# A change to a kernel

A Trainium2 kernel in raw Bass for eight cores. Each change is traced through the code before it is run; then its result is given, and at the end why.

## The inputs

From the reference program:

~~~python
D_MODEL = 1024
BATCH = 8
SEQ = 8192
DEPTH = 2
ATTN_WIDTH = D_MODEL // 2
HGRN_WIDTH = D_MODEL - ATTN_WIDTH
HEAD_DIM = 64
N_ATTN_HEADS = ATTN_WIDTH // HEAD_DIM
HGRN_EXPAND = 128
N_HGRN_HEADS = HGRN_WIDTH // HGRN_EXPAND
HGRN_HEAD_DIM = HGRN_WIDTH // N_HGRN_HEADS
DILATED_CONFIGS = ((128, 1), (512, 4), (2048, 16))
ATTN_BLOCK = 128
ROPE_THETA = 500000.0
ROPE_DIM = HEAD_DIM // 4
HGRN_CHUNK = 64
D_FF = 2816
FFN_RES_WEIGHT = 0.5
DEEPNORM_ALPHA = (2 * DEPTH) ** 0.25
DEEPNORM_BETA = (8 * DEPTH) ** -0.25
LN_EPS = 1e-5
RMS_EPS = 1e-6
N_SUBLAYERS = 3
IN_SPLITS = [int(s) for s in np.cumsum([ATTN_WIDTH] * 3 + [HGRN_WIDTH] * 3)]
IN_COLS = 3 * ATTN_WIDTH + 4 * HGRN_WIDTH
kernel_name = 'hybrid_dilated_attn_hgrn2_macaron'
def setup_inputs(seed: int = 0) -> dict:
    key = jax.random.key(seed)
    ks = jax.random.split(key, 16)
    nrm = jax.random.normal
    x = nrm(ks[0], (BATCH, SEQ, D_MODEL), jnp.float32)
    c = nrm(ks[1], (BATCH, D_MODEL), jnp.float32)
    positions = jnp.broadcast_to(jnp.arange(SEQ, dtype=jnp.int32)[None, :], (BATCH, SEQ))
    ln_g = 1.0 + 0.02 * nrm(ks[2], (DEPTH, N_SUBLAYERS, D_MODEL), jnp.float32)
    ln_b = 0.02 * nrm(ks[3], (DEPTH, N_SUBLAYERS, D_MODEL), jnp.float32)
    ada_w = nrm(ks[4], (DEPTH, D_MODEL, N_SUBLAYERS * 3 * D_MODEL), jnp.float32) * (0.1 * D_MODEL ** -0.5)
    ada_b = 0.02 * nrm(ks[5], (DEPTH, N_SUBLAYERS * 3 * D_MODEL), jnp.float32)
    ffn1_w_in = nrm(ks[6], (DEPTH, D_MODEL, 2 * D_FF), jnp.float32) * D_MODEL ** -0.5
    ffn1_w_out = nrm(ks[7], (DEPTH, D_FF, D_MODEL), jnp.float32) * (D_FF ** -0.5 * DEEPNORM_BETA)
    ffn2_w_in = nrm(ks[8], (DEPTH, D_MODEL, 2 * D_FF), jnp.float32) * D_MODEL ** -0.5
    ffn2_w_out = nrm(ks[9], (DEPTH, D_FF, D_MODEL), jnp.float32) * (D_FF ** -0.5 * DEEPNORM_BETA)
    mix_w_in = nrm(ks[10], (DEPTH, D_MODEL, IN_COLS), jnp.float32) * D_MODEL ** -0.5
    mix_w_out = nrm(ks[11], (DEPTH, D_MODEL, D_MODEL), jnp.float32) * (D_MODEL ** -0.5 * DEEPNORM_BETA)
    hgrn_norm_w = 1.0 + 0.02 * nrm(ks[12], (DEPTH, HGRN_WIDTH), jnp.float32)
    hgrn_lb_logits = 0.5 * nrm(ks[13], (DEPTH, HGRN_WIDTH), jnp.float32)
    return {'x': x, 'c': c, 'positions': positions, 'ln_g': ln_g, 'ln_b': ln_b,
            'ada_w': ada_w, 'ada_b': ada_b,
            'ffn1_w_in': ffn1_w_in, 'ffn1_w_out': ffn1_w_out,
            'ffn2_w_in': ffn2_w_in, 'ffn2_w_out': ffn2_w_out,
            'mix_w_in': mix_w_in, 'mix_w_out': mix_w_out,
            'hgrn_norm_w': hgrn_norm_w, 'hgrn_lb_logits': hgrn_lb_logits}
~~~

## The kernel

This version passes the check below. Parts that the changes do not touch are left out, as marked.

~~~python
import math
from contextlib import ExitStack
import numpy as np
import concourse.bass as bass
import concourse.mybir as mybir
from concourse.bass_utils import run_bass_kernel_spmd
F32 = mybir.dt.float32
BF16 = mybir.dt.bfloat16
I32 = mybir.dt.int32
AF = mybir.ActivationFunctionType
ALU = mybir.AluOpType
D = 1024
NCH = 8
DEPTH = 2
DFF = 2816
NHC = DFF // 128
# ... lines 17 to 22 left out
V_LNG = 144
V_LNB = 192
V_C = 240
V_NW = 248
V_LB = 256
NVEC = 264
# ... lines 29 to 33 left out
class Tracker:
    def __init__(self, nc, es):
        self.nc = nc
        self.es = es
# ... lines 38 to 40 left out
        self.engs = {"pe": nc.tensor, "act": nc.scalar, "dve": nc.vector, "pool": nc.gpsimd, "sp": nc.sync}
        for n in self.engs:
            self.sems[n] = es.enter_context(nc.semaphore("s_" + n))
            self.cnt[n] = 0
            self.seen[n] = {}
        self.dsems = {}
        self.alias = {}
    def dsem(self, name, soft=False):
        if name not in self.alias:
            key = "%s%d" % ("g" if soft else "q", len(self.alias))
            self.alias[name] = key
            if key not in self.dsems:
                self.dsems[key] = [self.es.enter_context(self.nc.semaphore("d_" + key)), 0]
# ... lines 54 to 57 left out
    def wait(self, en, tok):
        if tok is None:
            return
        if isinstance(tok, list):
            for t in tok:
                self.wait(en, t)
            return
        key, sem, val = tok
        if self.seen[en].get(key, 0) >= val:
            return
        self.engs[en].wait_ge(sem, val)
        self.seen[en][key] = val
    def op(self, en, deps, inst_fn):
        self.wait(en, deps)
        inst = inst_fn(self.engs[en])
        self.cnt[en] += 1
        inst.then_inc(self.sems[en], 1)
        return ("e_" + en, self.sems[en], self.cnt[en])
    def last(self, en):
        if self.cnt[en] == 0:
            return None
        return ("e_" + en, self.sems[en], self.cnt[en])
    def dma(self, en, deps, dname, out, in_):
        self.wait(en, deps)
        d = self.dsem(dname, en == "pool")
        self.engs[en].dma_start(out=out, in_=in_).then_inc(d[0], 16)
# ... lines 84 to 89 left out
    def barrier(self):
        toks = self.all_tokens()
        for en in self.engs:
            self.wait(en, toks)
        self.alias = {}
class Buf:
    def __init__(self, t):
        self.t = t
        self.w = {}
        self.r = {}
def _deps(reads, writes, deps, en=None):
# ... lines 101 to 117 left out
def opb(tr, en, reads, writes, fn, deps=None):
    tok = tr.op(en, _deps(reads, writes, deps, en), fn)
    _mark(tok, reads, writes)
    return tok
def dmab(tr, en, dname, reads, writes, out, in_, deps=None):
    tok = tr.dma(en, _deps(reads, writes, deps), dname, out, in_)
    _mark(tok, reads, writes)
    return tok
# ... lines 126 to 133 left out
def weave(gb, nb, ga, na):
    done = 0
    for i in range(nb):
        next(gb)
        while ga is not None and done * nb < (i + 1) * na:
            next(ga)
            done += 1
    for g in (ga, gb):
        if g is not None:
            for _ in g:
                pass
class Builder:
    def __init__(self, S, layers=DEPTH, debug_outs=(), stop_after=None):
        self.S = S
        self.layers = layers
        self.debug_outs = debug_outs
        self.stop_after = stop_after
    def sb(self, es, name, shape, dt):
        self.uid = getattr(self, "uid", 0) + 1
        return es.enter_context(self.nc.sbuf_tensor("sb%d_%s" % (self.uid, name), shape, dt))
    def ps(self, es, name, shape, dt=F32):
        self.uid = getattr(self, "uid", 0) + 1
        return es.enter_context(self.nc.psum_tensor("ps%d_%s" % (self.uid, name), shape, dt))
    def build(self):
        S = self.S
# ... lines 159 to 170 left out
        self.w_mix_in = dt_("mix_w_in", [DEPTH, D, IN_COLS], F32, kind="ExternalInput").ap()
        self.w_mix_out = dt_("mix_w_out", [DEPTH, D, D], F32, kind="ExternalInput").ap()
        self.out = dt_("out", [S, D], F32, kind="ExternalOutput").ap()
        def scratch(name, shape, dt):
            kind = "ExternalOutput" if name in self.debug_outs else "Internal"
            return dt_(name, shape, dt, kind=kind).ap()
        self.xT = [scratch("xT0", [D, S], F32), scratch("xT1", [D, S], F32)]
# ... lines 178 to 183 stand in the diff
            self.tr = Tracker(nc, es)
            self.setup(es)
            self.run_phases()
            self.tr.barrier()
        return nc
    def setup(self, es):
        nc, tr = self.nc, self.tr
# ... lines 191 to 197 left out
        self.vecs = self.sb(es, "vecs", [128, NVEC], F32)
        self.ada = self.sb(es, "ada", [128, DEPTH * 72], F32)
        self.msc = self.sb(es, "msc", [128, DEPTH * 72], F32)
# ... lines 201 to 206 stand in the diff
        t0 = tr.dma("sp", None, "setup_c", cst[:], self.consts_in)
        tok = tr.op("dve", t0, lambda e: e.tensor_copy(out=self.ident_f[:], in_=cst[:, 0:128]))
        tokb = tr.op("dve", tok, lambda e: e.tensor_copy(out=self.ident_b[:], in_=cst[:, 0:128]))
# ... lines 210 to 218 left out
        with ExitStack() as es2:
            vraw = self.sb(es2, "vraw", [128, 3, 128], F32)
            pst = self.ps(es2, "pst", [128, 512], F32)
# ... lines 222 to 233 left out
            tv = tr.op("dve", tp, lambda e: e.tensor_copy(out=self.vecs[:], in_=pst[:, 0:NVEC]))
# ... lines 235 to 252 left out
            ta = tr.op("dve", [tm, tv], lambda e: e.tensor_tensor(
                out=self.ada[:, 0:n], in0=psa[:, 0:n], in1=self.vecs[:, V_ADAB:V_ADAB + n], op=ALU.add))
            tlast = ta
            for l in range(self.layers):
                for sub in range(3):
                    base = l * 72 + sub * 24
                    rw = 1.0 if sub == 1 else 0.5
                    t1 = tr.op("dve", ta, lambda e: e.tensor_copy(out=self.msc[:, base:base + 8], in_=self.ada[:, base:base + 8]))
                    t2 = tr.op("dve", ta, lambda e: e.tensor_scalar(
                        out=self.msc[:, base + 8:base + 16], in0=self.ada[:, base + 8:base + 16],
                        scalar1=1.0, scalar2=None, op0=ALU.add))
# ... lines 264 to 275 stand in the diff
        d = self.nc.dram_tensor("dbg_" + name, list(shape), dt, kind="ExternalOutput").ap()
        self.tr.dma("sp", self.tr.all_tokens(), "dbg", d, ap)
# ... lines 278 to 298 left out
    def transpose_in(self):
        nc, tr, S = self.nc, self.tr, self.S
        with ExitStack() as es:
# ... lines 302 to 308 left out
            for it in range(S // 512):
# ... lines 310 to 313 left out
                for c in range(NCH):
# ... lines 315 to 320 left out
                    eng = "act" if c % 2 == 0 else "dve"
# ... lines 322 to 333 left out
        nc, tr, S = self.nc, self.tr, self.S
# ... lines 335 to 369 left out
    def rope_setup(self):
        nc, tr, S = self.nc, self.tr, self.S
        CW = min(2048, S)
        PI = math.pi
        with ExitStack() as es:
# ... lines 375 to 378 left out
            cK = Buf(None)
# ... lines 380 to 382 left out
            for i in range(S // CW):
# ... lines 384 to 388 left out
                C1 = 6.28125
                C2 = 2 * PI - C1
# ... lines 391 to 410 left out
            t4 = tr.op("dve", t3, lambda e: e.tensor_scalar(
                out=self.oml[:], in0=self.lbv[:], scalar1=-1.0, scalar2=1.0, op0=ALU.mult, op1=ALU.add))
            t5 = tr.op("dve", t3, lambda e: e.tensor_scalar(
                out=self.omn[:], in0=self.lbv[:], scalar1=-1.0, scalar2=None, op0=ALU.add))
            self.lb_tok = [t3, t4, t5]
            tr.barrier()
    def attn(self, l):
        nc, tr, S = self.nc, self.tr, self.S
        NSEG = S // 2048
        NIT = NSEG * 4
        with ExitStack() as es:
            B = lambda name, shape, dt: Buf(self.sb(es, name, shape, dt))
            P = lambda name, shape, dt=F32: Buf(self.ps(es, name, shape, dt))
            cK = Buf(None)
            cK.w = {t[0]: t for t in self.const_tok}
            wq = [B("a_wq%d" % k, [128, 1792], BF16) for k in range(NCH)]
            ht = [B("a_ht%d" % i, [128, NCH, 512], BF16) for i in range(4)]
            hv = B("a_hv", [128, NCH, 512], BF16)
# ... lines 429 to 440 left out
            acc = [B("a_ac%d" % h, [128, 2048], F32) for h in range(2)]
            rD = [B("a_rD%d" % i, [128, 512], F32) for i in range(2)]
            ao = B("a_ao", [128, 2048], BF16)
            pp = [P("a_pp%d" % i, [128, 512]) for i in range(2)]
            pss = [P("a_ps%d" % i, [128, 2, 512]) for i in range(2)]
            pn = [P("a_pn%d" % i, [128, 512]) for i in range(2)]
# ... lines 447 to 453 left out
            def load_h(s_, jl):
                t0 = s_ * 2048 + jl * 512
                dmab(tr, "sp", "a_lh%d" % jl, [], [ht[jl]], ht[jl].t[:],
                     self.hT[:, t0:t0 + 512].rearrange("(k p) t -> p k t", p=128))
# ... lines 458 to 466 left out
            def pre(n):
                s_, jl = divmod(n, 4)
# ... lines 469 to 593 left out
            def phaseB(i_):
# ... lines 595 to 659 left out
                def pv(o, blks, pt, has, first):
                    for h in range(2):
                        nd = pn[h]
                        for x, b in enumerate(blks):
# ... lines 664 to 670 left out
                            for cp in cps:
                                vb, vap = vsrc(o, b, cp)
# ... lines 673 to 680 left out
                def norm(T):
                    cols = slice(T * 512, (T + 1) * 512)
                    rd = rD[nxt("rD", 2)]
                    for h in range(2):
                        num = slice(h * 64, (h + 1) * 64)
                        den = slice((1 - h) * 64, (2 - h) * 64)
                        opb(tr, "act", [acc[h]], [rd], lambda e: e.activation(
                            out=rd.t[num, :].rearrange("p (r m) -> p r m", r=16), in_=quarter(acc[h], T)[den], func=AF.Ln))
# ... lines 689 to 695 stand in the diff
                if i_ == 0:
                    ld16(0, 0)
                    ld16(0, 1)
                ctx = scores(*units[0])
                for ui, (o, blks) in enumerate(units):
# ... lines 701 to 716 left out
                    nctx = scores(*units[ui + 1]) if ui + 1 < NU else None
                    yield
# ... lines 719 to 727 stand in the diff
                            av = quarter(acc[h], T)
                            opb(tr, "dve", [pn[h]], [acc[h]], lambda e: e.tensor_tensor(
                                out=av, in0=pn[h].t[:].rearrange("p (r m) -> p r m", r=16), in1=av, op=ALU.add))
                        norm(T)
                    ctx = nctx
                    yield
# ... lines 734 to 748 left out
            for n in range(4):
                for _ in pre(n):
                    pass
            for _ in phaseA(0):
                pass
            for i_ in range(NIT):
                ga, na = (phaseA(i_ + 1), 16 + (12 if i_ + 5 < NIT else 0)) if i_ + 1 < NIT else (None, 0)
                weave(phaseB(i_), 2 * NU, ga, na)
            tr.barrier()
    def mixer_out(self, l, src, dst):
        nc, tr, S = self.nc, self.tr, self.S
        T = 512
# ... lines 761 to 768 stand in the diff
        nwc = lambda h: self.vecs[:, V_NW + l * 4 + h:V_NW + l * 4 + h + 1]
        with ExitStack() as es:
            B = lambda name, shape, dt: Buf(self.sb(es, name, shape, dt))
            P = lambda name, shape, dt=F32: Buf(self.ps(es, name, shape, dt))
            cK = Buf(None)
            cK.w = {t[0]: t for t in self.const_tok + self.lb_tok + self.setup_tok}
            wh = [B("h_w%d" % i, [128, NCH, 512], BF16) for i in range(4)]
            wo = [B("h_wo%d" % i, [128, 2, D], BF16) for i in range(4)]
            ht = [B("h_ht%d" % i, [128, NCH, T], BF16) for i in range(2)]
            qs = [B("h_q%d" % h, [128, T], F32) for h in range(4)]
# ... lines 779 to 784 left out
            SG = [[B("h_SG%d%d" % (h, i), [128, T], BF16) for i in range(2)] for h in range(4)]
            VV = [[B("h_VV%d%d" % (c, i), [128, 512], BF16) for i in range(2)] for c in range(4)]
            sm = B("h_sm", [128, 4, 8], F32)
            ex = [B("h_ex%d" % i, [128, 4, 8], F32) for i in range(2)]
            W = B("h_W", [128, 512], F32)
# ... lines 790 to 796 stand in the diff
            ma = [B("h_ma%d" % i, [128, 4, T], BF16) for i in range(2)]
            xt = [[B("h_x%d%d" % (i, c), [128, T], F32) for c in range(NCH)] for i in range(2)]
            zb = [B("h_zb%d" % i, [128, T], BF16) for i in range(2)]
            zq = [B("h_zq%d" % i, [128, T], BF16) for i in range(2)]
            mean = B("h_mean", [128, T], F32)
            rstd = B("h_rstd", [128, T], F32)
            msq = rstd
# ... lines 804 to 807 left out
            psA = P("h_pA", [128, 512])
            psO = P("h_pO", [128, 512])
            psS = P("h_pS", [128, 512])
            psy = P("h_py", [128, 512])
            pst = [P("h_pt%d" % i, [128, 512]) for i in range(2)]
            cnt = {}
            def nxt(k, n):
# ... lines 815 to 821 stand in the diff
                    t = tr.dtok("h_w%d%d" % (g, hf))
                    wh[g].w[t[0]] = t
            for i in (2, 3, 0, 1):
                dmab(tr, "pool", "h_wo%d" % i, [], [wo[i]], wo[i].t[:],
# ... lines 826 to 835 left out
            def load_h(j):
                if j < NT:
                    b = j % 2
                    dmab(tr, "sp", "h_lh%d" % b, [], [ht[b]], ht[b].t[:],
                         self.hT[:, j * T:(j + 1) * T].rearrange("(k p) t -> p k t", p=128))
# ... lines 841 to 853 left out
            def proj(j, g, h):
                pq = pp[nxt("pp", 2)]
# ... lines 856 to 861 left out
            def a_f(j, h):
                pf = proj(j, 1, h)
                opb(tr, "act", [pf], [kg[h]], lambda e: e.activation(out=kg[h].t[:], in_=pf.t[:], func=AF.Sigmoid))
            def a_qg(j, i):
                h, w = divmod(i, 2)
                dst = SG[h][j % 2] if w else qs[h]
                pq = proj(j, 3 if w else 0, h)
                opb(tr, "act", [pq], [dst], lambda e: e.activation(out=dst.t[:], in_=pq.t[:], func=AF.Silu))
            def a_v(j, blk):
                pv = pp[nxt("pp", 2)]
                hb = ht[j % 2]
                for kc in range(NCH):
                    opb(tr, "pe", [wh[2], hb], [pv], lambda e: e.matmul(
# ... lines 875 to 881 stand in the diff
                        out=bb[h].t[:], in_=kg[h].t[:], func=AF.Ln, bias=lbc(h), scale=omc(h)))
                    opb(tr, "pool", [cK], [kg[h]], lambda e: e.tensor_scalar(
                        out=kg[h].t[:], in0=kg[h].t[:], scalar1=omn(h), scalar2=omc(h), op0=ALU.mult, op1=ALU.add))
            def a_scan(h):
                opb(tr, "dve", [rmask], [bb[h]], lambda e: e.tensor_tensor_scan(
                    out=bb[h].t[:], data0=rmask.t[:], data1=bb[h].t[:], initial=0.0, op0=ALU.mult, op1=ALU.add))
                b3 = bb[h].t[:].rearrange("p (n t) -> p n t", t=64)
                opb(tr, "dve", [bb[h]], [sm], lambda e: e.tensor_copy(out=sm.t[:, h, :].unsqueeze(2), in_=b3[:, :, 63:64]))
                b4 = bb[h].t[:].rearrange("p (n z t) -> p n z t", z=2, t=64)
                opb(tr, "dve", [sm], [bb[h]], lambda e: e.tensor_tensor(
                    out=b4[:, :, 0, :], in0=b4[:, :, 0, :],
                    in1=sm.t[:, h, :].rearrange("p (n z) -> p n z", z=2)[:, :, 0:1].to_broadcast([128, 4, 64]), op=ALU.subtract))
# ... lines 894 to 896 left out
            def a_exp(h):
                e = e1[h % 2]
                opb(tr, "act", [bb[h]], [e], lambda g: g.activation(out=e.t[:], in_=bb[h].t[:], func=AF.Exp))
                opb(tr, "act", [], [bb[h]], lambda g: g.activation(out=bb[h].t[:], in_=bb[h].t[:], func=AF.Exp, scale=-1.0))
                opb(tr, "pool", [qs[h], e], [QT[h]], lambda g: g.tensor_tensor(
                    out=QT[h].t[:], in0=qs[h].t[:], in1=e.t[:], op=ALU.mult))
# ... lines 903 to 909 stand in the diff
                        o = (h % 2) * 512 + c * 128
                        opb(tr, "pe", [KT[h], cK], [pq], lambda e: e.transpose(
                            pT[:, o:o + 128], KT[h].t[:, c * 128:(c + 1) * 128], self.ident_b[:]))
                opb(tr, "dve", [pq], [KK[h2]], lambda e: e.tensor_copy(
                    out=KK[h2].t[:], in_=pT[:, 0:1024].rearrange("p (k n) -> p k n", k=8)))
            def b_A(ch):
                c0 = ch * 128
# ... lines 917 to 939 left out
            def b_PS(j, ch):
                vb = VV[ch][j % 2]
# ... lines 942 to 950 left out
            def b_O(j, ch, am, sb):
                c0 = ch * 128
                vb = VV[ch][j % 2]
                for h in range(4):
                    hs = slice(h * 128, (h + 1) * 128)
                    opb(tr, "pe", [vb, am], [psO], lambda e: e.matmul(
# ... lines 957 to 981 stand in the diff
                for i, m in enumerate((0, 1, 2, 3, 4, 5, 6, 7)):
                    s_ = mat if m < 4 else mgt
                    opb(tr, "pe", [wo[m // 2], s_], [psy], lambda e: e.matmul(
                        psy.t[:], lhsT=wo[m // 2].t[:, m % 2, dc * 128:(dc + 1) * 128], rhs=s_.t[:, m % 4, :],
                        start=(i == 0), stop=(i == 7)))
                opb(tr, "dve", [psy, cK], [x], lambda e: e.scalar_tensor_tensor(
# ... lines 988 to 1050 stand in the diff
                            b_PS(p, ch)
                            sb_n = b_U(p, ch + 1) if ch < 3 else None
# ... lines 1053 to 1093 stand in the diff
        T = 512
        NT = S // T
        which = 0 if sub == 0 else 1
        base = l * 72 + sub * 24
        sh = lambda c: self.msc[:, base + c:base + c + 1]
        sc = lambda c: self.msc[:, base + 8 + c:base + 9 + c]
        gf = lambda c: self.msc[:, base + 16 + c:base + 17 + c]
        nb_ = l * 72 + (sub + 1) * 24
        sh2 = lambda c: self.msc[:, nb_ + c:nb_ + c + 1]
# ... lines 1103 to 1108 stand in the diff
            cK = Buf(None)
            cK.w = {t[0]: t for t in self.const_tok + self.setup_tok}
            w_in = self.sb(es, "w_in", [128, NCH, 2 * DFF], BF16)
            w_out = self.sb(es, "w_out", [128, NHC, D], BF16)
            wA = [Buf(w_in) for _ in range(NHC // 2)]
            wB = [Buf(w_out) for _ in range(NHC // 2)]
# ... lines 1115 to 1121 stand in the diff
            zqt = B("f_zqt", [128, T], F32)
            zsb = B("f_zsb", [128, T], BF16)
# ... lines 1124 to 1129 stand in the diff
            py = [P("f_py%d" % i, [128, 512]) for i in range(2)]
            pst = [P("f_ps%d" % i, [128, 512]) for i in range(2)]
            cnt = {}
            def nxt(k, n):
# ... lines 1134 to 1146 stand in the diff
            def mm1(t):
                for m in range(NHC):
                    i = nxt("pg", 2)
                    for half, pb in ((0, pg[i]), (1, pu[i])):
                        col0 = half * DFF + m * 128
                        for c in range(NCH):
                            opb(tr, "pe", [ht[c], wA[m // 2]], [pb], lambda e: e.matmul(
                                pb.t[:], lhsT=w_in[:, c, col0:col0 + 128], rhs=ht[c].t[:],
                                start=(c == 0), stop=(c == NCH - 1)))
                    s = sg[nxt("sg", 2)]
                    opb(tr, "act", [pg[i]], [s], lambda e: e.activation(out=s.t[:], in_=pg[i].t[:], func=AF.Silu))
                    opb(tr, "dve", [s, pu[i]], [hid[m]], lambda e: e.tensor_tensor(
                        out=hid[m].t[:], in0=s.t[:], in1=pu[i].t[:], op=ALU.mult))
                    yield
            def mm2(t):
# ... lines 1162 to 1173 stand in the diff
                            pb.t[:], lhsT=w_out[:, m, dc * 128:(dc + 1) * 128], rhs=hid[m].t[:],
                            start=(m == 0), stop=(m == NHC - 1)))
                    zc = z[dc]
                    opb(tr, "dve", [pb, cK], [zc], lambda e: e.scalar_tensor_tensor(
                        out=zc.t[:], in0=pb.t[:], scalar=gf(dc), in1=zc.t[:], op0=ALU.mult, op1=ALU.add))
                    q = qs if dc == 0 else zqt
# ... lines 1180 to 1184 left out
            def tail(t):
# ... lines 1186 to 1200 left out
                for dc in range(NCH):
                    eng = "dve" if dc % 2 == 0 else "pool"
# ... lines 1203 to 1207 left out
                    dmab(tr, "sp", "f_s%d" % dc, [zc], [], dst[dc * 128:(dc + 1) * 128, t * T:(t + 1) * T], zc.t[:])
                    if hdst is not None:
                        h = hb[dc % 2]
                        opb(tr, "act", [zc, cK], [h], lambda e: e.activation(
                            out=h.t[:], in_=zc.t[:], func=AF.Identity, bias=sh2(dc), scale=sc2(dc)))
                        dmab(tr, "sp", "f_sh%d" % (dc % 2), [h], [], hdst[dc * 128:(dc + 1) * 128, t * T:(t + 1) * T], h.t[:])
# ... lines 1214 to 1219 stand in the diff
            for m0 in range(0, NHC, 2):
                for half in range(2):
                    c0 = half * DFF + m0 * 128
                    b = wA[m0 // 2]
                    tok = tr.dma("pool", None, "w_a%d_%d" % (m0 // 2, half), w_in[:, :, c0:c0 + 256],
                                 self.w_ffn_in[which][l, :, c0:c0 + 256].rearrange("(c p) n -> p c n", p=128))
                    b.w[tok[0]] = tok
            for m0 in range(0, NHC, 2):
# ... lines 1228 to 1236 stand in the diff
                pass
            tr.barrier()
def host_consts():
# ... lines 1240 to 1281 left out
    S = 8192
# ... lines 1283 to 1286 left out
~~~

## The check

Each version is built for the chip and then run in the instruction-level simulator with its race detector on. The run must end, and the outputs must be finite and agree with the reference within bounds. A version can fail by a data race, a semaphore race, a deadlock, NaN or inf, wrong values, a read of memory that it has not written, or a refusal by the build. The simulator fills memory that was never written with NaN and refuses most reads of bytes that still belong to an earlier tile.

## Change 1, to the kernel above

~~~diff
--- before.py
+++ after.py
@@ -178,6 +178,7 @@
         self.mixT = scratch("mixT", [D, S], BF16)
         self.hT = scratch("hT", [D, S], BF16)
         self.vD = scratch("vD", [S, 1024], BF16)
+        self.lnr = scratch("lnr", [2, S], F32)
         self.cosT = scratch("cosT", [128, S], F32)
         self.sinT = scratch("sinT", [128, S], F32)
         with ExitStack() as es:
@@ -201,6 +202,7 @@
         self.lbv = self.sb(es, "lbv", [128, 8], F32)
         self.oml = self.sb(es, "oml", [128, 8], F32)
         self.omn = self.sb(es, "omn", [128, 8], F32)
+        self.cmb = self.sb(es, "cmb", [128, 32], F32)
         self.epst = self.sb(es, "epst", [128, 4], F32)
         es0 = ExitStack()
         cst = self.sb(es0, "cst", [128, NCST], F32)
@@ -264,12 +266,28 @@
                     tlast = tr.op("dve", ta, lambda e: e.tensor_scalar(
                         out=self.msc[:, base + 16:base + 24], in0=self.ada[:, base + 16:base + 24],
                         scalar1=1.0, scalar2=rw / ALPHA, op0=ALU.add, op1=ALU.mult))
+            tlast = self.combine(tlast, tv)
             self.setup_tok = [tlast, t1, t2, tv]
             self.dump("ada", self.ada[:], [128, DEPTH * 72])
             self.dump("msc", self.msc[:], [128, DEPTH * 72])
             self.dump("vecs", self.vecs[:], [128, NVEC])
             tr.barrier()
         es0.close()
+    def combine(self, tlast, tv):
+        tr = self.tr
+        tok = tlast
+        for l in range(self.layers):
+            g0 = V_LNG + (l * 3 + 1) * 8
+            b0 = V_LNB + (l * 3 + 1) * 8
+            m0 = l * 72 + 48
+            d0 = l * 16
+            ta = tr.op("dve", [tlast, tv], lambda e: e.tensor_tensor(
+                out=self.cmb[:, d0:d0 + 8], in0=self.vecs[:, g0:g0 + 8], in1=self.msc[:, m0 + 8:m0 + 16], op=ALU.mult))
+            tb = tr.op("dve", [tlast, tv], lambda e: e.tensor_tensor(
+                out=self.cmb[:, d0 + 8:d0 + 16], in0=self.vecs[:, b0:b0 + 8], in1=self.msc[:, m0 + 8:m0 + 16], op=ALU.mult))
+            tok = tr.op("dve", [ta, tb], lambda e: e.tensor_tensor(
+                out=self.cmb[:, d0 + 8:d0 + 16], in0=self.cmb[:, d0 + 8:d0 + 16], in1=self.msc[:, m0:m0 + 8], op=ALU.add))
+        return tok
     def dump(self, name, ap, shape, dt=F32):
         if not self.debug_outs:
             return
@@ -689,7 +707,7 @@
                     opb(tr, "act", [], [rd], lambda e: e.activation(out=rd.t[:], in_=rd.t[:], func=AF.Exp, scale=-1.0))
                     for h in range(2):
                         num = slice(h * 64, (h + 1) * 64)
-                        opb(tr, "dve", [acc[h], rd], [ao], lambda e: e.tensor_tensor(
+                        opb(tr, "pool", [acc[h], rd], [ao], lambda e: e.tensor_tensor(
                             out=ao.t[num, cols].rearrange("p (m r) -> p m r", r=16),
                             in0=acc[h].t[num, :].rearrange("p (r m) -> p m r", r=16)[:, T * 32:(T + 1) * 32, :],
                             in1=rd.t[num, :].rearrange("p (r m) -> p m r", r=16), op=ALU.mult))
@@ -719,9 +737,10 @@
                     pv(o, blks, *ctx, first=(ui >= 8 and (ui - 8) % 4 == 0))
                     if o == 2 and ui % 2 == 1:
                         k = ui // 2
-                        for h in range(2):
-                            opb(tr, "dve", [pn[h]], [acc[h]], lambda e: e.tensor_copy(
-                                out=acc[h].t[:, k * 512:(k + 1) * 512], in_=pn[h].t[:]))
+                        opb(tr, "dve", [pn[0]], [acc[0]], lambda e: e.tensor_copy(
+                            out=acc[0].t[:, k * 512:(k + 1) * 512], in_=pn[0].t[:]))
+                        opb(tr, "act", [pn[1]], [acc[1]], lambda e: e.copy(
+                            out=acc[1].t[:, k * 512:(k + 1) * 512], in_=pn[1].t[:]))
                     if ui >= 8 and (ui - 8) % 4 == 3:
                         T = (ui - 8) // 4
                         for h in range(2):
@@ -761,8 +780,6 @@
         NT = S // T
         base = l * 72 + 24
         gf = lambda c: self.msc[:, base + 16 + c:base + 17 + c]
-        gcol = lambda c: self.vecs[:, V_LNG + (l * 3 + 1) * 8 + c:V_LNG + (l * 3 + 1) * 8 + c + 1]
-        bcol = lambda c: self.vecs[:, V_LNB + (l * 3 + 1) * 8 + c:V_LNB + (l * 3 + 1) * 8 + c + 1]
         lbc = lambda h: self.lbv[:, l * 4 + h:l * 4 + h + 1]
         omc = lambda h: self.oml[:, l * 4 + h:l * 4 + h + 1]
         omn = lambda h: self.omn[:, l * 4 + h:l * 4 + h + 1]
@@ -790,7 +807,8 @@
             U = B("h_U", [128, 512], F32)
             STb = [B("h_STb%d" % i, [128, 512], BF16) for i in range(2)]
             AM = [B("h_AM%d" % i, [128, 512], BF16) for i in range(2)]
-            ob = B("h_O", [128, 4, T], F32)
+            ob_t = self.sb(es, "h_O", [128, 4, T], F32)
+            ob = [Buf(ob_t) for _ in range(4)]
             osq = [B("h_osq%d" % i, [128, T], BF16) for i in range(2)]
             rt = [B("h_rt%d" % i, [128, T], F32) for i in range(2)]
             mg = [B("h_mg%d" % i, [128, 4, T], BF16) for i in range(2)]
@@ -815,7 +833,7 @@
                 v = cnt.get(k, 0)
                 cnt[k] = v + 1
                 return v % n
-            for g in (1, 0, 3, 2):
+            for g in (2, 1, 0, 3):
                 for hf in range(2):
                     dmab(tr, "pool", "h_w%d%d" % (g, hf), [], [Buf(None)], wh[g].t[:, 4 * hf:4 * hf + 4, :],
                          self.w_mix_in[l, hf * 512:(hf + 1) * 512, 1536 + g * 512:2048 + g * 512].rearrange("(c p) n -> p c n", p=128))
@@ -875,7 +893,7 @@
                         pv.t[:], lhsT=hb.t[:, kc, blk * 128:(blk + 1) * 128], rhs=wh[2].t[:, kc, :],
                         start=(kc == 0), stop=(kc == NCH - 1)))
                 vb = VV[blk][j % 2]
-                opb(tr, "act", [pv], [vb], lambda e: e.copy(out=vb.t[:], in_=pv.t[:]))
+                opb(tr, "dve", [pv], [vb], lambda e: e.tensor_copy(out=vb.t[:], in_=pv.t[:]))
             def a_ln():
                 for h in range(4):
                     opb(tr, "act", [kg[h], cK], [bb[h]], lambda e: e.activation(
@@ -903,7 +921,7 @@
                 opb(tr, "pool", [kg[h], bb[h]], [KT[h]], lambda g: g.tensor_tensor(
                     out=KT[h].t[:], in0=kg[h].t[:], in1=bb[h].t[:], op=ALU.mult))
             def b_tr(h2):
-                pq = psO if h2 == 0 else psS
+                pq = psS
                 pT = pq.t.bitcast(BF16)
                 for h in (2 * h2, 2 * h2 + 1):
                     for c in range(4):
@@ -957,25 +975,25 @@
                         psO.t[:, hs], lhsT=vb.t[:, hs], rhs=am.t[:, hs], start=True, stop=False))
                     opb(tr, "pe", [sb, QT[h]], [psO], lambda e: e.matmul(
                         psO.t[:, hs], lhsT=sb.t[:, hs], rhs=QT[h].t[:, c0:c0 + 128], start=False, stop=True))
-                opb(tr, "dve", [psO], [ob], lambda e: e.tensor_copy(
-                    out=ob.t[:, :, c0:c0 + 128], in_=psO.t[:].rearrange("p (h t) -> p h t", h=4)))
+                opb(tr, "dve", [psO], ob, lambda e: e.tensor_copy(
+                    out=ob_t[:, :, c0:c0 + 128], in_=psO.t[:].rearrange("p (h t) -> p h t", h=4)))
             def b_sq(h):
-                opb(tr, "act", [ob], [osq[h % 2]], lambda e: e.activation(
-                    out=osq[h % 2].t[:], in_=ob.t[:, h, :], func=AF.Square))
+                opb(tr, "act", [ob[h]], [osq[h % 2]], lambda e: e.activation(
+                    out=osq[h % 2].t[:], in_=ob_t[:, h, :], func=AF.Square))
             def b_rms(j, h):
-                pq = psA if h % 2 == 0 else psS
+                pq = psA if h % 2 == 0 else psO
                 r = rt[h % 2]
                 opb(tr, "pe", [osq[h % 2], cK], [pq], lambda e: e.matmul(
                     pq.t[:], lhsT=self.ones_h[:], rhs=osq[h % 2].t[:], start=True, stop=True))
                 opb(tr, "act", [pq, cK], [r], lambda e: e.activation(
                     out=r.t[:], in_=pq.t[:], func=AF.Ln, bias=self.epsc(RMS_EPS), scale=1.0))
                 opb(tr, "act", [], [r], lambda e: e.activation(out=r.t[:], in_=r.t[:], func=AF.Exp, scale=-0.5))
-                opb(tr, "pool", [r], [ob], lambda e: e.tensor_tensor(
-                    out=ob.t[:, h, :], in0=ob.t[:, h, :], in1=r.t[:], op=ALU.mult))
+                opb(tr, "pool", [r], [ob[h]], lambda e: e.tensor_tensor(
+                    out=ob_t[:, h, :], in0=ob_t[:, h, :], in1=r.t[:], op=ALU.mult))
             def b_go(j, h):
                 g = mg[j % 2]
-                opb(tr, "dve", [ob, SG[h][j % 2], cK], [g], lambda e: e.scalar_tensor_tensor(
-                    out=g.t[:, h, :], in0=ob.t[:, h, :], scalar=nwc(h), in1=SG[h][j % 2].t[:], op0=ALU.mult, op1=ALU.mult))
+                opb(tr, "dve", [ob[h], SG[h][j % 2], cK], [g], lambda e: e.scalar_tensor_tensor(
+                    out=g.t[:, h, :], in0=ob_t[:, h, :], scalar=nwc(h), in1=SG[h][j % 2].t[:], op0=ALU.mult, op1=ALU.mult))
             def c_mm(j, dc):
                 x = xt[j % 2][dc]
                 mgt, mat = mg[j % 2], ma[j % 2]
@@ -988,63 +1006,59 @@
                     out=x.t[:], in0=psy.t[:], scalar=gf(dc), in1=x.t[:], op0=ALU.mult, op1=ALU.add))
                 z, q = zb[dc % 2], zq[dc % 2]
                 opb(tr, "act", [x], [z], lambda e: e.copy(out=z.t[:], in_=x.t[:]))
-                opb(tr, "act", [x], [q], lambda e: e.activation(out=q.t[:], in_=x.t[:], func=AF.Square))
-            def c_st(dc):
+                opb(tr, "pool", [x], [q], lambda e: e.tensor_tensor(out=q.t[:], in0=x.t[:], in1=x.t[:], op=ALU.mult))
+            def c_st(j, dc):
+                x = xt[j % 2][dc]
+                dmab(tr, "sp", "h_sx%d%d" % (j % 2, dc), [x], [], dst[dc * 128:(dc + 1) * 128, j * T:(j + 1) * T], x.t[:])
                 z, q = zb[dc % 2], zq[dc % 2]
                 for s_, b in ((z, pst[0]), (q, pst[1])):
                     opb(tr, "pe", [s_, cK], [b], lambda e: e.matmul(
                         b.t[:], lhsT=self.ones_b[:], rhs=s_.t[:], start=(dc == 0), stop=(dc == NCH - 1)))
-            def c_fin():
+            def c_fin(j):
                 opb(tr, "act", [pst[0]], [mean], lambda e: e.activation(out=mean.t[:], in_=pst[0].t[:], func=AF.Copy, scale=1.0 / D))
-                opb(tr, "act", [pst[0]], [msq], lambda e: e.activation(out=msq.t[:], in_=pst[0].t[:], func=AF.Square, scale=1.0 / D))
-                opb(tr, "dve", [pst[1]], [msq], lambda e: e.scalar_tensor_tensor(
-                    out=msq.t[:], in0=pst[1].t[:], scalar=1.0 / D, in1=msq.t[:], op0=ALU.mult, op1=ALU.subtract))
+                opb(tr, "act", [pst[0]], [rstd], lambda e: e.activation(out=rstd.t[:], in_=pst[0].t[:], func=AF.Square, scale=1.0 / D))
+                opb(tr, "dve", [pst[1]], [rstd], lambda e: e.scalar_tensor_tensor(
+                    out=rstd.t[:], in0=pst[1].t[:], scalar=1.0 / D, in1=rstd.t[:], op0=ALU.mult, op1=ALU.subtract))
                 opb(tr, "act", [cK], [rstd], lambda e: e.activation(
                     out=rstd.t[:], in_=rstd.t[:], func=AF.Ln, bias=self.epsc(LN_EPS), scale=1.0))
                 opb(tr, "act", [], [rstd], lambda e: e.activation(out=rstd.t[:], in_=rstd.t[:], func=AF.Exp, scale=-0.5))
-            def t_dc(j, dc):
-                x = xt[j % 2][dc]
-                eng = "dve" if dc % 2 == 0 else "pool"
-                opb(tr, eng, [mean], [x], lambda e: e.tensor_tensor(out=x.t[:], in0=x.t[:], in1=mean.t[:], op=ALU.subtract))
-                opb(tr, eng, [rstd], [x], lambda e: e.tensor_tensor(out=x.t[:], in0=x.t[:], in1=rstd.t[:], op=ALU.mult))
-                opb(tr, "act", [cK], [x], lambda e: e.activation(
-                    out=x.t[:], in_=x.t[:], func=AF.Identity, bias=bcol(dc), scale=gcol(dc)))
-            def t_store(j):
-                b = j % 2
-                for c in range(NCH):
-                    dmab(tr, "sp", "h_sx%d%d" % (b, c), [xt[b][c]], [], dst[c * 128:(c + 1) * 128, j * T:(j + 1) * T], xt[b][c].t[:])
+                dmab(tr, "sp", "h_sm", [mean], [], self.lnr[0:1, j * T:(j + 1) * T], mean.t[0:1, :])
+                dmab(tr, "sp", "h_sr", [rstd], [], self.lnr[1:2, j * T:(j + 1) * T], rstd.t[0:1, :])
             load_h(0)
             load_h(1)
             load_x(0)
             load_a(0)
             load_x(1)
             load_a(1)
-            CS = {6: 0, 8: 1, 10: 2, 12: 3, 13: 4, 14: 5, 15: 6, 16: 7}
-            BS = {4: 0, 7: 1, 10: 2, 13: 3}
+            C1 = {8: 0, 10: 1, 12: 2, 14: 3, 16: 4, 18: 5}
+            C2 = {0: 6, 2: 7}
+            BS = {7: 0, 10: 1, 13: 2, 16: 3}
+            ok = lambda j: 0 <= j < NT
             for p in range(-1, NT + 2):
-                hasA = p + 1 < NT
-                hasB = 0 <= p < NT
-                hasC = 0 <= p - 1 < NT
-                hasT = 0 <= p - 2 < NT
                 am = None
                 for s in range(20):
-                    if hasT:
-                        if s < 8:
-                            t_dc(p - 2, s)
-                        if s == 8:
-                            t_store(p - 2)
-                        if s == 9:
+                    if ok(p - 2):
+                        if s in C2:
+                            c_mm(p - 2, C2[s])
+                        if s - 1 in C2:
+                            c_st(p - 2, C2[s - 1])
+                        if s == 3:
+                            c_fin(p - 2)
                             load_x(p)
                             load_a(p)
-                    if 0 <= p - 1 < NT and s == 0:
-                        b_go(p - 1, 2)
-                        b_go(p - 1, 3)
-                    if hasB:
-                        if s in (1, 2):
-                            b_tr(s - 1)
-                        if s == 2:
+                    if ok(p - 1):
+                        if s < 4:
+                            b_rms(p - 1, s)
+                        if s in (0, 1):
+                            b_sq(s + 2)
+                        if 1 <= s < 5:
+                            b_go(p - 1, s - 1)
+                    if ok(p):
+                        if s in (4, 5):
+                            b_tr(s - 4)
+                        if s == 5:
                             sb = b_U(p, 0)
-                        if s == 3:
+                        if s == 6:
                             am = b_A(0)
                         if s in BS:
                             ch = BS[s]
@@ -1053,41 +1067,32 @@
                             am_n = b_A(ch + 1) if ch < 3 else None
                             b_O(p, ch, am, sb)
                             am, sb = am_n, sb_n
-                        if s == 15:
+                        if s == 19:
                             b_sq(0)
                             b_sq(1)
-                        if s >= 16:
-                            b_rms(p, s - 16)
+                    if ok(p + 1):
+                        if s < 4:
+                            a_v(p + 1, s)
+                        elif s < 8:
+                            a_f(p + 1, s - 4)
+                        elif s < 16:
+                            a_qg(p + 1, s - 8)
+                        if s == 16:
+                            a_ln()
+                            load_h(p + 3)
                         if s in (16, 17):
-                            b_sq(s - 14)
-                        if s >= 18:
-                            b_go(p, s - 18)
-                    if hasA:
-                        if s < 4:
-                            a_f(p + 1, s)
-                        elif s < 12:
-                            a_qg(p + 1, s - 4)
-                        if s == 12:
-                            a_ln()
-                        if s in (13, 14):
-                            a_scan(2 * s - 26)
-                            a_scan(2 * s - 25)
-                        if 14 <= s < 18:
-                            a_v(p + 1, s - 14)
-                        if s == 15:
+                            a_scan(2 * s - 32)
+                            a_scan(2 * s - 31)
+                        if s == 17:
                             a_ex(p + 1)
-                        if s in (16, 17):
-                            a_exp(2 * s - 32)
-                            a_exp(2 * s - 31)
-                        if s == 18:
-                            load_h(p + 3)
-                    if hasC:
-                        if s in CS:
-                            c_mm(p - 1, CS[s])
-                        if s - 1 in CS:
-                            c_st(CS[s - 1])
-                        if s == 18:
-                            c_fin()
+                        if s in (18, 19):
+                            a_exp(2 * s - 36)
+                            a_exp(2 * s - 35)
+                    if ok(p - 1):
+                        if s in C1:
+                            c_mm(p - 1, C1[s])
+                        if s - 1 in C1:
+                            c_st(p - 1, C1[s - 1])
             tr.barrier()
     def ffn(self, l, sub, src, dst, hdst=None):
         nc, tr, S = self.nc, self.tr, self.S
@@ -1103,6 +1108,8 @@
         sc2 = lambda c: self.msc[:, nb_ + 8 + c:nb_ + 9 + c]
         gcol = lambda c: self.vecs[:, V_LNG + (l * 3 + sub) * 8 + c:V_LNG + (l * 3 + sub) * 8 + c + 1]
         bcol = lambda c: self.vecs[:, V_LNB + (l * 3 + sub) * 8 + c:V_LNB + (l * 3 + sub) * 8 + c + 1]
+        pg_ = lambda c: self.vecs[:, V_LNG + (l * 3 + 1) * 8 + c:V_LNG + (l * 3 + 1) * 8 + c + 1]
+        pb_ = lambda c: self.vecs[:, V_LNB + (l * 3 + 1) * 8 + c:V_LNB + (l * 3 + 1) * 8 + c + 1]
         with ExitStack() as es:
             B = lambda name, shape, dt: Buf(self.sb(es, name, shape, dt))
             P = lambda name, shape, dt=F32: Buf(self.ps(es, name, shape, dt))
@@ -1115,7 +1122,8 @@
             ht = [B("f_h%d" % c, [128, T], BF16) for c in range(NCH)]
             hid = [B("f_hid%d" % m, [128, T], BF16) for m in range(NHC)]
             z = [B("f_z%d" % c, [128, T], F32) for c in range(NCH)]
-            xc = [B("f_xc%d" % i, [128, T], F32) for i in range(3)]
+            NXC = 2 if sub == 2 else 3
+            xc = [B("f_xc%d" % i, [128, T], F32) for i in range(NXC)]
             sg = [B("f_sg%d" % i, [128, T], F32) for i in range(2)]
             zs = B("f_zs", [128, T], F32)
             qs = B("f_qs", [128, T], F32)
@@ -1124,6 +1132,9 @@
             qsb = B("f_qsb", [128, T], BF16)
             mean = B("f_mean", [128, T], F32)
             rstd = B("f_rstd", [128, T], F32)
+            pren = sub == 2
+            mi = [B("f_mi%d" % i, [128, T], F32) for i in range(2)] if pren else None
+            ri = [B("f_ri%d" % i, [128, T], F32) for i in range(2)] if pren else None
             hb = [B("f_hb%d" % i, [128, T], BF16) for i in range(2)] if hdst is not None else None
             pg = [P("f_pg%d" % i, [128, 512]) for i in range(2)]
             pu = [P("f_pu%d" % i, [128, 512]) for i in range(2)]
@@ -1134,13 +1145,31 @@
                 v = cnt.get(k, 0)
                 cnt[k] = v + 1
                 return v % n
+            def rload(t):
+                if pren:
+                    for i, b in enumerate((mi[t % 2], ri[t % 2])):
+                        dmab(tr, "sp", "f_lr%d%d" % (t % 2, i), [], [b], b.t[:],
+                             self.lnr[i:i + 1, t * T:(t + 1) * T].partition_broadcast(128))
+            def norm(t, b):
+                opb(tr, "pool", [mi[t % 2]], [b], lambda e: e.tensor_tensor(
+                    out=b.t[:], in0=b.t[:], in1=mi[t % 2].t[:], op=ALU.subtract))
+                opb(tr, "dve", [ri[t % 2]], [b], lambda e: e.tensor_tensor(
+                    out=b.t[:], in0=b.t[:], in1=ri[t % 2].t[:], op=ALU.mult))
             def xload(t, c):
-                b = xc[c % 3]
-                dmab(tr, "sp", "f_lc%d" % (c % 3), [], [b], b.t[:], src[c * 128:(c + 1) * 128, t * T:(t + 1) * T])
+                b = xc[c % NXC]
+                dmab(tr, "sp", "f_lc%d" % (c % NXC), [], [b], b.t[:], src[c * 128:(c + 1) * 128, t * T:(t + 1) * T])
             def hmake(t, c):
-                b = xc[c % 3]
+                b = xc[c % NXC]
+                s_, o_ = sc(c), sh(c)
+                if pren:
+                    norm(t, b)
+                    s_, o_ = self.cmb[:, l * 16 + c:l * 16 + c + 1], self.cmb[:, l * 16 + 8 + c:l * 16 + 9 + c]
                 opb(tr, "act", [b, cK], [ht[c]], lambda e: e.activation(
-                    out=ht[c].t[:], in_=b.t[:], func=AF.Identity, bias=sh(c), scale=sc(c)))
+                    out=ht[c].t[:], in_=b.t[:], func=AF.Identity, bias=o_, scale=s_))
+            def znorm(t, c):
+                norm(t, z[c])
+                opb(tr, "act", [cK], [z[c]], lambda e: e.activation(
+                    out=z[c].t[:], in_=z[c].t[:], func=AF.Identity, bias=pb_(c), scale=pg_(c)))
             def zload(t):
                 for c in range(NCH):
                     dmab(tr, "sp", "f_lz%d" % c, [], [z[c]], z[c].t[:], src[c * 128:(c + 1) * 128, t * T:(t + 1) * T])
@@ -1162,12 +1191,13 @@
                 for dc in range(NCH):
                     if t + 1 < NT and dc < 4:
                         if dc == 0:
-                            for c in range(3):
+                            rload(t + 1)
+                            for c in range(NXC):
                                 xload(t + 1, c)
                         for c in (2 * dc, 2 * dc + 1):
                             hmake(t + 1, c)
-                            if c + 3 < NCH:
-                                xload(t + 1, c + 3)
+                            if c + NXC < NCH:
+                                xload(t + 1, c + NXC)
                     pb = py[dc % 2]
                     for m in range(NHC):
                         opb(tr, "pe", [hid[m], wB[m // 2]], [pb], lambda e: e.matmul(
@@ -1214,6 +1244,13 @@
                     yield
                 if t + 1 < NT:
                     zload(t + 1)
+                    if pren:
+                        yield
+                        yield
+                        for c in range(NCH):
+                            znorm(t + 1, c)
+                            yield
+            rload(0)
             for c in range(NCH):
                 xload(0, c)
                 hmake(0, c)
@@ -1228,9 +1265,12 @@
                 dmab(tr, "pool", "w_b%d" % (m0 // 2), [], [wB[m0 // 2]], w_out[:, m0:m0 + 2, :],
                      self.w_ffn_out[which][l, m0 * 128:(m0 + 2) * 128, :].rearrange("(m p) d -> p m d", p=128))
             zload(0)
+            if pren:
+                for c in range(NCH):
+                    znorm(0, c)
             pending = None
             for t in range(NT):
-                weave(mm1(t), NHC, pending, 12 if pending is not None else 0)
+                weave(mm1(t), NHC, pending, 0 if pending is None else 22 if pren and t < NT else 12)
                 mm2(t)
                 pending = tail(t)
             for _ in pending:
~~~

### Trace

1. The diff, in order.
 - DRAM scratch `lnr` [2, S] F32 is added.
 - Persistent SBUF `cmb` [128, 32] F32 is added, and `combine` fills it.
 - In `attn`, the `ao` product moves to "pool", and the evacuation of `pn[1]` moves to "act".
 - In the mixer, `gcol` and `bcol` go. `ob` becomes four Bufs over one tensor. The weight order changes. The `a_v` copy moves to "dve".
 - `b_tr` uses only `psS`, and `b_rms` uses `psA`/`psO`. The square `q` goes to "pool".
 - `c_st` stores the raw x. `c_fin` stores mean and rstd rows, `t_dc` and `t_store` are removed, and the stage table is rewritten.
 - In `ffn`, `NXC` is added, as are `mi`, `ri`, `rload`, `norm` and `znorm`. `hmake` changes, the tail grows and the weave counts change.

2. `combine`. For l=0, g0 = 144+8 = 152, b0 = 200, m0 = 48 and d0 = 0. For l=1, g0 = 176, b0 = 224, m0 = 120 and d0 = 16, so the last column is 31 of 32. Does the third op read unfinished columns? It waits on `[ta, tb]`. `msc` columns m0..m0+7 come from `t1`, an earlier DVE op; the wait on `tlast`, a later count on the same "dve" semaphore, covers it. The returned tok is the last DVE count, and it enters `setup_tok`. Values: with y = n·g + b, the input is n·(g·s) + (b·s + sh), which is what `cmb` holds. Closed.

3. `attn`. The "pool" product reads `acc[h]` and `rd` and writes `ao`, all of them SBUF, so GpSimd touches no PSUM. The "act" copy reads `pn[1]` while "dve" reads `pn[0]`. Each is [128, 512] F32, 2 KiB, its own bank, so there is no collision. `opb` lists both Bufs, so the following matmul and the later `acc` readers wait.

4. Mixer `ob`. `b_O` passes `ob`, a list of four Bufs, as its writes, and each head's op lists only `ob[h]`. `b_O(p, 0)` runs at s=7, after `b_go(p-1, 3)` at s=4. `b_rms(0)` at s=0 precedes `b_sq(2)` in the same stage, so `osq[0]` is consumed first, and s=1 does the same for `osq[1]`.

5. Rotating buffers. `SG[h][(p+1)%2]` is written at s=8..15, and the same slot for p-1 was read at s=1..4. `kg` is rewritten at s=4..7, after `a_exp` of the previous trip consumed it at s=18, 19. `ht[(p+1)%2]` is last read at s=15, and `load_h(p + 3)` follows at s=16 into the same parity. Every access names its Buf, so its order comes from tokens.

6. Output statistics. For tile j, chunks 0..5 run in trip p=j+1 at s=8..18, with `c_st(5)` at s=19. Chunks 6 and 7 run in trip p=j+2 at s=0 and 2, with `c_st(7)` at s=3, then `c_fin`. The next `start` on `pst` is at s=9. The last trip, p = NT+1, handles j = NT-1. Is `xt` overwritten before its store? `c_st` reads x by DMA through `dmab`, and `load_x(p)` into the same parity comes after it with x as a write. `mg[(p-2)%2]` is read at s=0 and 2, while `b_go(p-1)` fills the other slot. This closes by parity.

7. PSUM in the mixer. `b_rms(3)` at s=3 uses `psO`, and the first `b_O` uses it at s=7. `b_tr` at s=4 and 5 reuses `psS`: the second transpose set has `psS` as a write after the "dve" copy listed it as a read. Each op carries its Buf. The unprinted bodies of `b_A` and `b_PS` are not judged.

8. `lnr`. `c_fin` writes row 0 and row 1 from partition 0 of `mean` and `rstd`. The mixer ends in `tr.barrier()`, whose waits cover the DMA tokens, before `rload` in `ffn` reads. `rload` requests 128 partitions from `self.lnr[i:i + 1, ...].partition_broadcast(128)`. Whether the result keeps a size-1 middle dim is not settled by the lines.

9. `ffn` order. `mm2(t)` calls `rload(t + 1)` into slot (t+1)%2, and `tail(t)` runs `znorm(t + 1)` during `mm1(t + 1)`. `mm2(t + 1)` then loads slot t%2. At t=0, `mi[0]` comes from `rload(0)`, and `znorm(0, c)` uses it before `mm2(0)`. `xload` with NXC=2 reloads slot c%2 after `hmake(t, c)` has read it. `z` is reloaded only after its store was issued with `[zc]` as a read. No stale slot appears.

10. SBUF for `ffn` with sub=2, in bytes per partition, T=512, NHC=22:
 - `w_in` 8·5632·2 = 90112
 - `w_out` 22·1024·2 = 45056, running 135168
 - `ht` 8192, running 143360
 - `hid` 22528, running 165888
 - `z` 16384, running 182272
 - `xc` 2·2048 = 4096, running 186368
 - `sg` 4096, running 190464
 - `zs`, `qs` 4096, running 194560
 - `zqt` 2048, running 196608
 - `zsb`, `qsb` 2048, running 198656
 - `mean`, `rstd` 4096, running 202752
 - `mi`, `ri` 4·2048 = 8192, running 210944

 With `hdst` absent, `hb` adds nothing.

11. Persistent tensors with printed sizes: `vecs` 1056, `ada` 576, `msc` 576, `lbv`/`oml`/`omn` 96, `cmb` 128, `epst` 16, together 2448. The total is 213392. The Trainium skill's SBUF page gives 224 KiB less 16 KiB of descriptor scratch, about 208 KiB = 212992. The sum is already 400 over. `ident_f` and `ident_b` also live on; each takes a 128-column copy, so at F32 and BF16 they would add 768, for 214160. `ones_b` and `ones_h` add more; their shapes are unprinted.

12. Does the earlier version contradict that limit? Its largest `ffn` had `xc` at 6144, `hb` at 2048 and no `mi`/`ri`: 210944 - 8192 + 2048 + 2048 = 206848. With 2320 of printed persistents that is 209168, or 209936 with the identities. It fits below 212992 with about 3 KiB left. The change nets +6144 against the old sub=2 layout and +4096 against the old largest, more than that room. Cutting `xc` from three to two recovers only 2048. The suspicion stands.

13. Weighing. The schedules, slots and banks traced close through `opb`/`dmab` tokens. The space total exceeds the documented usable figure, and allocation happens at build, before any run, on every schedule. The remaining doubt is the exact capacity that the allocator enforces, since the skill's figure is approximate and the excess is small. The forecast is a refusal for space in the sub=2 `ffn`. If it does fit, the riskiest new access is the `lnr` read, ordered by the mixer's closing barrier.

Verdict before the run: the build refuses it (chance of passing: 30 in 100).

### Result

The version was refused by the build.

~~~text
AssertionError: ran out of SBUF while allocating tensor sb312_f_ri0 (dt.float32[128, 512]); need 2048B, have 416B (base=228928, top=229344)
  line 314, in run_phases: self.ffn(l, 2, self.xT[cur], self.xT[1 - cur])
  line 1137, in ffn: ri = [B("f_ri%d" % i, [128, T], F32) for i in range(2)] if pren else None
  line 1114, in <lambda>: B = lambda name, shape, dt: Buf(self.sb(es, name, shape, dt))
  line 153, in sb: return es.enter_context(self.nc.sbuf_tensor("sb%d_%s" % (self.uid, name), shape, dt))
~~~

## Trying a fix

Steps 10 to 12 found this space fault. Here `f_ri0` needs 2048 B and 416 remain; `f_ri1` follows, so 3680 are missing. Step 9's order ends `znorm(t)` before `rload(t + 1)`: one `mi` and one `ri` suffice, saving 4096.

~~~diff
--- before.py
+++ after.py
@@ -1134,6 +1134,6 @@
             rstd = B("f_rstd", [128, T], F32)
             pren = sub == 2
-            mi = [B("f_mi%d" % i, [128, T], F32) for i in range(2)] if pren else None
-            ri = [B("f_ri%d" % i, [128, T], F32) for i in range(2)] if pren else None
+            mi = [B("f_mi", [128, T], F32)] * 2 if pren else None
+            ri = [B("f_ri", [128, T], F32)] * 2 if pren else None
             hb = [B("f_hb%d" % i, [128, T], BF16) for i in range(2)] if hdst is not None else None
             pg = [P("f_pg%d" % i, [128, 512]) for i in range(2)]
~~~

One `mi` and one `ri` end at 228928 and leave 416 bytes, and `hb` is absent in this call. Both list entries are one Buf, so each `rload` waits for the previous tile's reads, all issued earlier; no wait points forward. The main risk is code that the refusal hid: the shape that `partition_broadcast(128)` gives a two-dimensional row slice, and the rewritten mixer schedule. Passing is more likely than not. Chance of passing: 70 in 100.

The patched version failed with a data race.

~~~text
RaceCondition: Serialization hazard (Pool instruction with Q7 core 0 reading SBUF partitions 64-79 then Pool instruction with Q7 core 4 reading SBUF partitions 64-79): the earlier instruction is Pool instruction #332 and engine Pool is only synchronized with Pool instructions through #331 when the current instruction issues; two Q7 cores both reading, or both writing, the same 16 SBUF partitions at the same time can corrupt data and hang the Pool engine (seen on trn2 hardware). Make the Pool engine wait for the earlier instruction's completion before it issues the current one.
Earlier instruction:
I-20360 :  PL TensorTensor out=[dt.bfloat16@sb151_a_ao_set+131072:[[2048, 64], [1, 512]]] in=[dt.float32@sb148_a_ac1_set+131072:[[2048, 64], [1, 32], [128, 16]], dt.float32@sb149_a_rD0_set+32768:[[512, 64], [1, 32], [32, 16]]] op=AluOpType.mult  update:S[s_pool]++1
Current instruction:
[cut]
~~~

### A second try, on top of the first

The first fault is gone: the build now finishes, and a race that the refusal hid shows. In `attn`, Pool instruction #332 is the h=1 `ao` product that the change moved from "dve" to "pool". It starts at partition 64, so Q7 core 0 reads partitions 64-79 of `acc[1]`. In the cut current instruction core 4 reads 64-79, so it starts at partition 0, likely a 128-partition operation in a left-out line. Pool is synchronised only through #331, and no Buf dependency supplies the missing wait. `norm` must wait for #332 before Pool continues; the opposite order, wide instruction then h=1, needs the same wait before each product. Waiting inside `norm` covers every neighbour and keeps the move. The change's other Pool products span all 128 partitions.

~~~diff
--- before.py
+++ after.py
@@ -708,8 +708,10 @@
                     for h in range(2):
                         num = slice(h * 64, (h + 1) * 64)
+                        tr.wait("pool", tr.last("pool"))
                         opb(tr, "pool", [acc[h], rd], [ao], lambda e: e.tensor_tensor(
                             out=ao.t[num, cols].rearrange("p (m r) -> p m r", r=16),
                             in0=acc[h].t[num, :].rearrange("p (r m) -> p m r", r=16)[:, T * 32:(T + 1) * 32, :],
                             in1=rd.t[num, :].rearrange("p (r m) -> p m r", r=16), op=ALU.mult))
+                    tr.wait("pool", tr.last("pool"))
                 if i_ == 0:
                     ld16(0, 0)
~~~

Each product now starts after every earlier Pool compute instruction has finished, and no later one starts before the h=1 product is complete. `norm` holds no yield, so `weave` cannot place work between these lines. The waits name counts of instructions already issued, so they add no deadlock and no space. The mixer and the sub=2 `ffn` have not been shown to run yet; a further race or wrong values there is the remaining risk. Chance of passing: 80 in 100.

The patched version passed the check.

The run confirms both repairs for the check; the patched version was not run on a chip. The last patch cures the race. "the same wait before each product" is too wide: h=0 starts at partition 0, as the wide instruction does, so the wait before h=0 is extra order between those two; before h=1 the rule asks for a wait too, but `opb` already gives it, since `ao` is a write of h=0 as well; the wait after h=1 is the one that was missing. The single `mi` and `ri` lose the spare slot for early `rload`. That the other instruction starts at partition 0 and reaches past partition 63 follows from core 4 reading 64-79; its 128 partitions and its place were a guess at left-out lines.

## Why change 1 failed

Two rules decide the case. The first comes from the message: each tensor must fit under the allocator's `top`. Before the change the `sub == 2` branch had 2592 bytes free. The change adds 8192 for `mi` and `ri` and 128 for `cmb`, and `NXC` gives back 2048: a net 6272.

The second concerns Pool. Q7 cores are counted from an operand's start partition, so instructions with different starts can put two cores on the same 16 partitions. The Trainium skill's page "GPSIMD Engine Reference" states that a core begins the next instruction when its own share is done. Two reads are enough for the hazard, and the message says that Pool was synchronized only through #331 when the current instruction issued, so no token had supplied a wait for #332. Before the change the half-height `ao` products ran on "dve", so they were no Pool instructions.

On a chip. The build refuses this version, so no program exists and nothing reaches a chip.

The trace in hindsight. Steps 10 and 11 decided the refusal. Step 11, "The sum is already 400 over", is a true partial sum against 212992: it counts only 2448 bytes of persistent tensors. One figure is false. Step 12, "about 3 KiB left": the old largest `ffn` had 206848 local bytes above 21952, so 544 were left.

The skill's approximate 208 KiB agrees with the message only if `base` includes 16384 of scratch, which is not printed; then about 212,800 are usable.

The second fault went unnamed. Step 3 checked the move to "pool" for PSUM access and did not ask which Q7 core serves partitions 64-127. Step 13, "close through `opb`/`dmab` tokens", is therefore false for the `ao` product. Step 8 left the broadcast shape open; the patched version keeps that line, so the check accepts it. Step 7 left `b_A` and `b_PS` unjudged, as unprinted.

To carry over. When a change adds tiles to a phase that nearly fills SBUF, sum that branch's per-partition bytes, subtract only what the same branch gives up, and include persistent tensors and reserved space before comparing with the limit. When it moves work to Pool, compare the operands' start partitions and ranges over Pool instructions with no wait for the earlier one between them: where two different cores would both read, or both write, the same 16 partitions, the later instruction needs a wait for the earlier one or an explicit drain.
